# A change to a kernel

A Trainium2 kernel in raw Bass. Each change is traced through the code before it is run; then its result is given, and at the end why.

## The inputs

From the reference program:

~~~python
D_MODEL = 1024
BATCH = 1
SEQ = 512
DEPTH = 1
D_LRU = 1024
LRU_HEADS = 16
LRU_HEAD_DIM = D_LRU // LRU_HEADS
CONV_WIDTH = 4
LRU_C = 8.0
D_POOL = 512
POOL_WINDOWS = (2, 4, 8, 16)
POOL_GROUPS = len(POOL_WINDOWS)
POOL_GROUP_DIM = D_POOL // POOL_GROUPS
D_IN = 2 * D_LRU + D_POOL + 2 * D_MODEL
N_GROUPS = 4
EXPERTS_PER_GROUP = 8
N_EXPERTS = N_GROUPS * EXPERTS_PER_GROUP
TOP_K_EXPERT = 2
D_EXPERT = 512
EXPERT_BLOCK = 256
PLE_DIM = 256
EPS = 1e-6
kernel_name = "hybrid_rglru_pool_hmoe_ple"
_drawn_inputs = setup_inputs
def setup_inputs(seed: int = 0) -> dict:
    key = jax.random.key(seed)
    ks = jax.random.split(key, 32)
    L, D = DEPTH, D_MODEL
    nrm = lambda k, shape, scale: jax.random.normal(k, shape, jnp.float32) * scale
    a_lo, a_hi = 0.9 ** (1.0 / LRU_C), 0.999 ** (1.0 / LRU_C)
    a0 = jax.random.uniform(ks[9], (L, D_LRU), jnp.float32, a_lo, a_hi)
    return {
        "x": nrm(ks[0], (BATCH, SEQ, D), 1.0),
        "p": nrm(ks[1], (DEPTH, BATCH, SEQ, PLE_DIM), 1.0),
        "norm_mix_g": 1.0 + nrm(ks[2], (L, D), 0.05),
        "w_in": nrm(ks[3], (L, D, D_IN), D ** -0.5),
        "conv_w": nrm(ks[4], (L, CONV_WIDTH, D_LRU), CONV_WIDTH ** -0.5),
        "conv_b": nrm(ks[5], (L, D_LRU), 0.02),
        "w_rg": nrm(ks[6], (L, LRU_HEADS, LRU_HEAD_DIM, LRU_HEAD_DIM), LRU_HEAD_DIM ** -0.5),
        "b_rg": nrm(ks[7], (L, D_LRU), 0.02),
        "w_ig": nrm(ks[8], (L, LRU_HEADS, LRU_HEAD_DIM, LRU_HEAD_DIM), LRU_HEAD_DIM ** -0.5),
        "b_ig": nrm(ks[10], (L, D_LRU), 0.02),
        "lru_lambda": jnp.log(a0) - jnp.log1p(-a0),
        "w_pool": nrm(ks[11], (L, POOL_GROUPS, POOL_GROUP_DIM, POOL_GROUP_DIM), POOL_GROUP_DIM ** -0.5),
        "pool_scale": 1.0 + nrm(ks[12], (L, D_POOL), 0.05),
        "w_up_a": nrm(ks[13], (L, D_LRU, D), D_LRU ** -0.5),
        "w_up_b": nrm(ks[14], (L, D_POOL, D), D_POOL ** -0.5),
        "w_out": nrm(ks[15], (L, D, D), D ** -0.5),
        "norm_ffn_g": 1.0 + nrm(ks[16], (L, D), 0.05),
        "w_router_group": nrm(ks[17], (L, D, N_GROUPS), D ** -0.5),
        "b_router_group": nrm(ks[18], (L, N_GROUPS), 0.01),
        "w_router_expert": nrm(ks[19], (L, D, N_EXPERTS), D ** -0.5),
        "b_router_expert": nrm(ks[20], (L, N_EXPERTS), 0.01),
        "w_gate_e": nrm(ks[21], (L, N_EXPERTS, D, D_EXPERT), D ** -0.5),
        "w_up_e": nrm(ks[22], (L, N_EXPERTS, D, D_EXPERT), D ** -0.5),
        "w_down_e": nrm(ks[23], (L, N_EXPERTS, D_EXPERT, D), D_EXPERT ** -0.5),
        "norm_ple_g": 1.0 + nrm(ks[24], (L, D), 0.05),
        "w_ple": nrm(ks[25], (L, PLE_DIM, D), PLE_DIM ** -0.5),
        "w_ple_gate": nrm(ks[26], (L, D, D), D ** -0.5),
        "final_norm_g": 1.0 + nrm(ks[27], (D,), 0.05),
    }
def setup_inputs(seed=0):
    import zlib
    import numpy as np
    out = dict(_drawn_inputs(seed))
    spreads = {}
    factors = {'b_rg': 23.68,
     'b_ig': 17.827,
     'b_router_group': 3.137,
     'b_router_expert': 3.835,
     'norm_ple_g': 6.846}
    for name, (base, spread) in spreads.items():
        noise = np.random.default_rng([zlib.crc32(name.encode()), seed]).standard_normal(out[name].shape)
        drawn = base * np.exp(spread * noise) if base else spread * noise
        out[name] = __import__('jax').numpy.asarray(drawn.astype(out[name].dtype))
    for name, factor in factors.items():
        out[name] = (out[name] * factor).astype(out[name].dtype)
    return out
~~~

## The kernel

This version passes the check below. Parts that the changes do not touch are left out, as marked.

~~~python
from contextlib import ExitStack
import concourse.bass as bass
from concourse import mybir
ALU = mybir.AluOpType
ACT = mybir.ActivationFunctionType
AX = mybir.AxisListType
F32 = mybir.dt.float32
F32R = mybir.dt.float32r
BF16 = mybir.dt.bfloat16
I32 = mybir.dt.int32
U32 = mybir.dt.uint32
P = 128
EPS = 1e-6
LRU_C = 8.0
WINDOWS = (2, 4, 8, 16)
# ... lines 16 to 18 left out
SLOT = 4096
LEAD = 9
C = 64
BIG = 1e30
def build(nc, x, p, norm_mix_g, w_in, conv_w, conv_b, w_rg, b_rg, w_ig, b_ig, lru_lambda, w_pool, pool_scale,
          w_up_a, w_up_b, w_out, norm_ffn_g, w_router_group, b_router_group, w_router_expert, b_router_expert,
          w_gate_e, w_up_e, w_down_e, norm_ple_g, w_ple, w_ple_gate, final_norm_g, out):
    _, S, D = x.shape
    TT = S // P
    KD = D // P
    NX = conv_w.shape[2] // P
    NB = w_up_b.shape[1] // P
    NG = b_router_group.shape[1]
    NE = b_router_expert.shape[1]
# ... lines 33 to 36 left out
    NL = NG + NE
    HALF = D // 2
    FAR = 4096
    PAIRS = NE // 2
    TEAM = 4
    TEAMS = NE // TEAM
    assert NE % 4 == 0 and S == 512 and D == 1024
    loads = [(which, e) for which in range(2) for e in range(2)]
    for first in range(2, NE, 2):
# ... lines 46 to 58 left out
    for n, (kind, first, _) in enumerate(blocks):
# ... lines 60 to 66 left out
    with ctx:
# ... lines 68 to 76 left out
        PAD = WINDOWS[-1]
# ... lines 78 to 133 left out
        def xT(k):
            return (gain, junk)[k // 4][:, k % 4 * TEAM * C:(k % 4 + 1) * TEAM * C]
        def rows_high(i):
            return r2_r[:, i * D:(i + 1) * D].rearrange("p (k q) -> p k q", k=KD)
        def rows_low(i):
            return (r4_r[:, D:2 * D] if i == 0 else r1_r[:, (i - 1) * D:i * D]).rearrange("p (k q) -> p k q", k=KD)
        def h1_by_k(i):
            return h1[:, i, :].rearrange("p (q k) -> p k q", k=KD)
        h1_whole = ring[:, 0, :].rearrange("p (i d) -> p i d", i=TT)
        pick = sb("pick", [P, TT, TEAM, C], F32R)
# ... lines 144 to 157 left out
        before = sb("before", [P, P], BF16)
        ones = sb("ones", [P, P], BF16)
        iota = sb("iota", [P, C])
        fold = sb("fold", [P, NL])
        token = sb("token", [P, TT])
        rcount = sb("rcount", [P, PAD])
# ... lines 164 to 170 left out
        gain_col = sb("gain_col", [P, KD])
# ... lines 172 to 174 left out
        def by_expert(at):
            return at.rearrange("p (i e) -> p i e", i=TT)
        el = by_expert(sig[:, 0:TT * NE])
        cand = by_expert(sig[:, TT * NE:2 * TT * NE])
        routed = by_expert(sig[:, 2 * TT * NE:3 * TT * NE])
        oh1 = by_expert(sig[:, 3 * TT * NE:4 * TT * NE])
# ... lines 181 to 183 left out
        routed_bf = sb("routed_bf", [P, TT, NE], BF16)
        place = sb("place", [P, NE, TT])
        info = sb("info", [P, NE, TT, 3])
        rounds_i = sb("rounds_i", [P, 1], I32)
        row_base = sb("row_base", [P, 1])
# ... lines 189 to 194 stand in the diff
        x_back = [sem(f"x_back{i}") for i in range(TT)]
        small_in = sem("small_in")
        lru_in = sem("lru_in")
# ... lines 198 to 208 left out
        prm_ready = sem("prm_ready")
# ... lines 210 to 275 left out
        rows_low_ready = sem("rows_low_ready")
        pick_ready = sem("pick_ready")
        xT_psum = sem("xT_psum")
        xT_ready = sem("xT_ready")
# ... lines 280 to 327 left out
        def split_high(act, n, h):
            act.wait_ge(half_in[n % 2][h], 16 * sum(1 for m, g in halves if m <= n and m % 2 == n % 2 and g == h))
            nc.scalar.activation(high_half(n, h), whole_half(n, h), ACT.Copy).then_inc(high_ready, 1)
        def split_low(eng, api, n, h):
            eng.wait_ge(high_ready, halves.index((n, h)) + 1)
            api.tensor_tensor(low_half(n, h), whole_half(n, h), high_half(n, h),
                              ALU.subtract).then_inc(low_ready[low_engine[n, h]], 1)
        gate_steps = [(h, slice(k, k + KD // 2)) for h in range(2) for k in (0, KD // 2)]
        def gate_low(dve, step):
            h, ks = gate_steps[step]
            dve.wait_ge(pg_high_ready, step + 1)
            for k in range(ks.start, ks.stop):
                ins = nc.vector.scalar_tensor_tensor(out=gate_part("low", h)[:, k, :], in0=gate_part("whole", h)[:, k, :],
# ... lines 341 to 351 stand in the diff
        def wslot(n, k):
            return expert_slots[n % LEAD].rearrange("p (k f) -> p k f", k=k)
        wple = ring[:, 2, 0:KP * D].rearrange("p (k n) -> p k n", k=KP)
        p_rows = ring[:, 2, KP * D:KP * D + TT * KP * P].rearrange("p (i n) -> p i n", i=TT)
        pT = ring[:, 2, KP * D + TT * KP * P:KP * D + 2 * TT * KP * P].rearrange("p (k t) -> p k t", k=KP)
        def y_back(i, k):
            at = (2 * (i % 2) + k) * D
            return ring[:, 7 - 4 * (i // 2), at:at + D]
# ... lines 360 to 379 left out
        def _(sp):
# ... lines 381 to 384 left out
            def load_expert(n):
                which, e = loads[n]
# ... lines 387 to 391 left out
            def load_part(n, first, last, landed_):
                which, e = loads[n]
                src = (w_gate_e, w_up_e, w_down_e)[which][0, e].rearrange("(p k) n -> p (k n)", p=P)
                part = slice(first * SLOT // 4, last * SLOT // 4)
                sp.dma_start(expert_slots[n % LEAD][:, part], src[:, part]).then_inc(landed_, 16)
            def small_loads():
# ... lines 398 to 410 left out
                sp.dma_start(gain_col[:, :], norm_ffn_g[0].rearrange("(p k) -> p k", p=P)).then_inc(lru_in, 16)
# ... lines 412 to 415 left out
            for n, h in halves:
                kind, first, _ = blocks[n]
# ... lines 418 to 423 left out
                sp.dma_start(whole_half(n, h), dense(w, 4 * h, col0 + first * P)).then_inc(half_in[n % 2][h], 16)
# ... lines 425 to 439 left out
            def load_gate(step):
                h, ks = gate_steps[step]
                sp.dma_start(gate_part("whole", h)[:, ks, :], wg[:, ks, h * HALF:(h + 1) * HALF]).then_inc(pg_in[step], 16)
            rounds = sp.value_load(rounds_i[0:1, 0:1], min_val=1, max_val=S // C)
            final = sp.snap(rounds * PAIRS - PAIRS)
            with sp.Fori(0, rounds) as r:
                n0 = sp.snap(r * PAIRS)
                def wait_expert_read(n):
                    which, e = loads[n]
                    sp.wait_ge((gate_psum, gate_up_psum, y_psum)[which], n0 + (e // 2 + 1))
# ... lines 450 to 479 left out
                with sp.If(n0 < final):
                    for n in range(LEAD):
                        wait_expert_read(max(range(n, 3 * NE, LEAD)))
# ... lines 483 to 489 left out
                with sp.Else():
                    wait_expert_read(max(range(6, 3 * NE, LEAD)))
                    sp.dma_start(p_rows, p[0, 0].rearrange("(i p) n -> p i n", p=P)).then_inc(p_in, 16)
                    sp.dma_start(wple, w_ple[0].rearrange("(k p) n -> p k n", p=P)).then_inc(wple_in, 16)
                    wait_expert_read(max(range(8, 3 * NE, LEAD)))
                    load_gate(0)
            sp.wait_ge(row_free, rounds * PAIRS + 2)
# ... lines 497 to 503 left out
            sp.wait_ge(h1_restored, rounds * TT)
            sp.dma_start(final_gain, final_norm_g.partition_broadcast(P)).then_inc(final_gain_in, 16)
            for q in range(2 * TT - 1):
                i, h = (q // 2, q % 2) if q < 2 * TT - 2 else (TT - 1, 1)
                part = slice(h * HALF, (h + 1) * HALF)
                sp.wait_ge(final_ready, q + 1)
                sp.dma_start(out[0, i * P:(i + 1) * P, part], result(i)[:, part]).then_inc(stored, 16)
            sp.wait_ge(stored, 16 * 2 * TT)
        @block.gpsimd
        def _(pool):
            steps = 0
            def after(ins):
                nonlocal steps
                steps += 1
                ins.then_inc(pool_step, 1)
                pool.wait_ge(pool_step, steps)
# ... lines 520 to 525 left out
            nc.gpsimd.affine_select(out=ident[:, :], in_=ident[:, :], compare_op=ALU.not_equal, fill=1.0, base=0,
                                    pattern=[[-1, P]], channel_multiplier=1).then_inc(const_ready, 1)
            nc.gpsimd.memset(diag[:, :, :, :], 0.0).then_inc(zero_ready, 1)
# ... lines 529 to 535 stand in the diff
            nc.gpsimd.memset(row_base[:, :], float(FAR)).then_inc(const_ready, 1)
            pool.wait_ge(const_ready, 8)
            nc.gpsimd.memset(xbp[:, :, 0:PAD], 0.0).then_inc(pool_step, 1)
            nc.gpsimd.memset(wsum[:, :, 0:PAD], 0.0).then_inc(pool_step, 1)
# ... lines 540 to 542 left out
            after(nc.gpsimd.affine_select(out=fold[:, :], in_=fold[:, :], compare_op=ALU.not_equal, fill=1.0, base=0,
                                          pattern=[[-1, NL]], channel_multiplier=1))
            nc.gpsimd.affine_select(out=fold[:, :], in_=fold[:, :], compare_op=ALU.not_equal, fill=1.0, base=-64,
                                    pattern=[[-1, NL]], channel_multiplier=1).then_inc(fold_ready, 1)
# ... lines 547 to 552 left out
            pool.wait_ge(prm_ready, 2)
            for g, w in enumerate(WINDOWS):
# ... lines 555 to 565 left out
                nc.gpsimd.tensor_tensor(xbp[:, g, PAD:W], dst[:, PAD:W], xbp[:, g, PAD:W],
                                        ALU.subtract).then_inc(pooled, 1)
                pool.wait_ge(pooled, g + 1)
            low(5)
            for i in range(TT - 1):
                if i >= 1:
                    pool.wait_ge(rows_low_ready, i)
                rows_split(pool, nc.gpsimd, i)
            pool.wait_ge(rounds_ready, 1)
            rounds = pool.value_load(rounds_i[0:1, 0:1], min_val=1, max_val=S // C)
# ... lines 576 to 593 left out
        def _(act):
            steps = 0
            def after(ins):
                nonlocal steps
                steps += 1
                ins.then_inc(act_chain, 1)
                act.wait_ge(act_chain, steps)
            act.dma_start(gain[0:1, :], norm_mix_g[0:1, :]).then_inc(gain_in, 16)
            def norm(q, src):
                after(nc.scalar.activation(junk[:, :], src, ACT.Square, accum_out=ssq[:, q:q + 1]))
                nc.scalar.activation(std[:, q:q + 1], ssq[:, q:q + 1], ACT.Sqrt, bias=eps[:, 0:1],
                                     scale=1.0 / D).then_inc(std_done, 1)
            def copy_transposed(q, dst, banks):
# ... lines 607 to 609 left out
                nc.scalar.activation(dst_k, bank[banks[q % 4]][:, :].rearrange("p (k t) -> p k t", k=4),
                                     ACT.Copy).then_inc(ut_ready, 1)
# ... lines 612 to 624 left out
            nc.scalar.activation(spt[:, 1, :], spt[:, 0, :], ACT.Exp, scale=-1.0).then_inc(decay_exp, 1)
            act.wait_ge(lru_in, 16 * 11)
            nc.scalar.activation(diag_high, diag, ACT.Copy).then_inc(diag_high_ready, 1)
            split_high(act, 1, 0)
            def conv_tap(c):
# ... lines 630 to 634 left out
                nc.scalar.activation(xc[:, c % 4, :], bank[t % 4][:, :], ACT.Identity, bias=col(4, c),
                                     scale=tap(3, c)).then_inc(conv_base, 1)
            def xc_split(c):
# ... lines 638 to 640 left out
                nc.scalar.activation(xc_high(c), xc[:, c % 4, :], ACT.Copy).then_inc(xc_high_ready, 1)
# ... lines 642 to 658 left out
            def gelu(c):
# ... lines 660 to 666 left out
                nc.scalar.activation(gel[:, b, :], gel[:, b, :], ACT.Sigmoid, scale=GELU_SCALE).then_inc(gsig_ready, 1)
            def ha_split(c):
# ... lines 669 to 671 left out
                nc.scalar.activation(ha_high(c), ha[:, c, :], ACT.Copy).then_inc(ha_high_ready, 1)
            def pool_scaled(g):
                act.wait_ge(mixed, g + 1)
                nc.scalar.activation(hb_high[:, g, :], bank[4 + g][:, :], ACT.Copy,
                                     scale=prm[:, 8 * NX + g:8 * NX + g + 1]).then_inc(hb_ready, 1)
# ... lines 677 to 687 left out
            def merged_split(j):
                act.wait_ge(merged_sum, j + 1)
                nc.scalar.activation(merged_high[:, j, :], merged[:, j, :], ACT.Copy).then_inc(merged_high_ready, 1)
# ... lines 691 to 718 left out
            def row_norm(i):
                after(nc.scalar.activation(junk[:, :], h1[:, i, :], ACT.Square, accum_out=ssq[:, TT + i:TT + i + 1]))
                nc.scalar.activation(std[:, TT + i:TT + i + 1], ssq[:, TT + i:TT + i + 1], ACT.Sqrt, bias=eps[:, 0:1],
                                     scale=1.0 / D).then_inc(row_std_done, 1)
            def copy_row_half(i, h):
# ... lines 724 to 726 left out
                nc.scalar.activation(h1T(i)[:, 4 * h:4 * h + 4, :],
                                     bank[4 + (2 * i + h) % 3][:, :].rearrange("p (k t) -> p k t", k=4),
                                     ACT.Copy).then_inc(rows_ready, 1)
            def row_high(i):
                nc.scalar.activation(rows_high(i), h1_by_k(i), ACT.Copy).then_inc(rows_high_ready, 1)
            def copy_scores(i):
                act.wait_ge(scores_psum, i + 1)
                nc.scalar.activation(scoresT(i), bank[0][0:64 + NL, i * P:(i + 1) * P], ACT.Copy).then_inc(scores_ready, 1)
            def row_square(i, h):
                half = slice(h * HALF, (h + 1) * HALF)
                at = (2 - h) * TT + i
                return nc.scalar.activation(junk[:, i % 2 * HALF:(i % 2 + 1) * HALF], h1[:, i, half], ACT.Square, accum_out=ssq[:, at:at + 1])
            def second_half_norm(i):
                after(row_square(i, 1))
                nc.scalar.activation(std[:, TT + i:TT + i + 1], ssq[:, TT + i:TT + i + 1], ACT.Sqrt,
                                     bias=std[:, 2 * TT + i:2 * TT + i + 1], scale=1.0 / D).then_inc(row_std_done, 1)
# ... lines 743 to 745 left out
            after(nc.scalar.activation(std[:, 3 * TT - 2:3 * TT], ssq[:, 3 * TT - 2:3 * TT], ACT.Identity, bias=eps[:, 0:1],
                                       scale=1.0 / D))
# ... lines 748 to 764 left out
            nc.scalar.activation(hT[0:64 + NL, 1:3, :],
                                 bank[0][0:64 + NL, (TT - 2) * P:TT * P].rearrange("p (i t) -> p i t", i=2),
                                 ACT.Copy).then_inc(scores_ready, 1)
            row_high(TT - 1)
            act.wait_ge(gdiff_ready, 1)
# ... lines 770 to 775 stand in the diff
                                     scale=gain_col[:, k:k + 1]).then_inc(xT_ready, 1)
            def sigmoid(n0, m):
                act.wait_ge(factor_ready, n0 + (m + 1))
# ... lines 779 to 781 left out
                nc.scalar.activation(sig[:, :], bank[2][:, :], ACT.Sigmoid, scale=factor[:, m, 1:2]).then_inc(sig_ready, 1)
            def scale_y(n0, m):
                act.wait_ge(y_psum, n0 + (m + 1))
                act.wait_ge(row_free, n0 + (m + 1))
                nc.scalar.activation(yrow(m)[:, HALF:D], y_bank(m, 1)[:, :], ACT.Copy, scale=factor[:, m, 0:1]).then_inc(y_stored, 1)
# ... lines 787 to 796 stand in the diff
                        scale_y(n0, 2 * team - 1)
                    sigmoid(n0, 2 * team + 1)
                    if team == 0:
                        scale_y(n0, 0)
# ... lines 801 to 807 stand in the diff
            def gate_high(step):
                h, ks = gate_steps[step]
                act.wait_ge(pg_in[step], 16)
                for k in range(ks.start, ks.stop):
                    ins = nc.scalar.activation(gate_part("high", h)[:, k, :], gate_part("whole", h)[:, k, :], ACT.Copy,
                                               scale=ple_gain_col[:, k:k + 1])
                ins.then_inc(pg_high_ready, 1)
            def copy_ple(q):
                act.wait_ge(ple_psum, q + 1)
                nc.scalar.activation(ple[:, q // 2, (q % 2) * HALF:(q % 2 + 1) * HALF], ple_bank(q)[:, :],
                                     ACT.Copy).then_inc(ple_ready, 1)
            act.wait_ge(pT_psum, 1)
            nc.scalar.activation(pT[:, 0, :], bank[6][:, :], ACT.Copy).then_inc(pT0_ready, 1)
# ... lines 821 to 827 left out
            def gate_sigmoid(q):
# ... lines 829 to 834 left out
                nc.scalar.activation(psig[:, q % 2, 0:width], gate_bank(q)[:, 0:width], ACT.Sigmoid,
                                     scale=rstd[:, 2 * TT + i:2 * TT + i + 1]).then_inc(pg_sig, 1)
# ... lines 837 to 869 left out
            for q in [*range(TT, LAST - 1), LAST]:
# ... lines 871 to 881 left out
                nc.scalar.activation(std[:, n:n + 1], ssq[:, i:i + 1], ACT.Sqrt, bias=rstd[:, i:i + 1],
                                     scale=1.0 / D).then_inc(std_done, 1)
# ... lines 884 to 888 left out
        def _(dve):
            v = nc.vector
            steps = 0
            def after(ins):
                nonlocal steps
                steps += 1
                ins.then_inc(dve_chain, 1)
                dve.wait_ge(dve_chain, steps)
# ... lines 897 to 901 left out
            def uT_split(q, high=uT_high, low=uT_low):
                i, h = q // 2 % TT, q % 2
                dve.wait_ge(ut_ready, q + 1)
                part = slice(4 * h, 4 * h + 4), slice(i * P, (i + 1) * P)
                v.tensor_tensor(low[:, part[0], part[1]], bank[4 + q % 4][:, :].rearrange("p (k t) -> p k t", k=4),
                                high[:, part[0], part[1]], ALU.subtract).then_inc(ut_low, 1)
# ... lines 908 to 920 left out
            v.tensor_copy(prm[:, :], bank[3][:, 0:NV]).then_inc(prm_ready, 1)
            dve.wait_ge(prm_ready, 1)
# ... lines 923 to 927 left out
            after(v.tensor_scalar(spt[:, 3, :], spt[:, 1, :], 2.0, None, ALU.add))
            after(v.reciprocal(spt[:, 3, :], spt[:, 3, :]))
# ... lines 930 to 932 left out
            for odd in (13, 11, 9, 7, 5, 3):
                after(v.scalar_tensor_tensor(out=spt[:, 5, :], in0=spt[:, 5, :], scalar=1.0 / odd, in1=spt[:, 4, :],
                                             op0=ALU.add, op1=ALU.mult))
            after(v.scalar_tensor_tensor(out=spt[:, 5, :], in0=spt[:, 5, :], scalar=1.0, in1=spt[:, 3, :],
# ... lines 937 to 944 stand in the diff
                t = position["xa", c]
                z, y = bank[t % 4], xc[:, c % 4, :]
                dve.wait_ge(conv_base, c + 1)
                for d in (1, 2, 3):
                    ins = v.scalar_tensor_tensor(out=y[:, d:S], in0=z[:, 0:S - d], scalar=tap(3 - d, c), in1=y[:, d:S],
                                                 op0=ALU.mult, op1=ALU.add)
# ... lines 951 to 954 left out
            def xc_split(c):
# ... lines 956 to 958 left out
                v.tensor_tensor(xc_low(c), xc[:, c % 4, :], xc_high(c), ALU.subtract).then_inc(xc_low_ready, 1)
            def lru(c, meanwhile=None):
# ... lines 961 to 963 left out
                v.tensor_scalar(q, t, -1.0, 1.0, ALU.mult, ALU.add).then_inc(sqrt_free, 1)
# ... lines 965 to 973 left out
                v.tensor_tensor_scan(ha[:, c, :], a, t, 0.0, ALU.mult, ALU.add).then_inc(scan_done, 1)
# ... lines 975 to 985 left out
            def ha_split(c):
                dve.wait_ge(ha_high_ready, c + 1)
                v.tensor_tensor(ha_low[:, c, :], ha[:, c, :], ha_high(c), ALU.subtract).then_inc(ha_low_ready, 1)
            def pool_split(g):
                dve.wait_ge(hb_ready, g + 1)
                v.scalar_tensor_tensor(out=hb_low[:, g, :], in0=bank[4 + g][:, :],
                                       scalar=prm[:, 8 * NX + g:8 * NX + g + 1], in1=hb_high[:, g, :], op0=ALU.mult,
                                       op1=ALU.subtract).then_inc(hb_low_ready, 1)
            def merge_up(kind, j):
# ... lines 995 to 999 left out
                else:
# ... lines 1001 to 1003 left out
                    v.tensor_tensor(merged[:, j, :], merged[:, j, :], gate_a(j), ALU.add).then_inc(merged_sum, 1)
            def merged_split(j):
                dve.wait_ge(merged_high_ready, j + 1)
                v.tensor_tensor(merged_low[:, j, :], merged[:, j, :], merged_high[:, j, :],
                                ALU.subtract).then_inc(merged_low_ready, 1)
            def residual(q):
# ... lines 1010 to 1013 left out
                v.tensor_tensor(res, res, bank[t % 4][:, :], ALU.add).then_inc(h1_ready, 1)
# ... lines 1015 to 1027 left out
            def route(half, meanwhile=None):
                at = slice(2 * half, 2 * half + 2)
# ... lines 1030 to 1034 left out
                for i in range(2 * half, 2 * half + 2):
                    ins = v.scalar_tensor_tensor(out=el[:, i, :].rearrange("p (g e) -> p g e", g=NG),
                                                 in0=g4[:, 2, i, :].unsqueeze(2).to_broadcast([P, NG, PG]), scalar=-2 * BIG,
                                                 in1=lg[:, i, NG:NL].rearrange("p (g e) -> p g e", g=NG),
                                                 op0=ALU.mult, op1=ALU.add)
                after(ins)
                first_max(el[:, at, :], NE, t4[:, 2, at], t4[:, 3, at], cand[:, at, :], oh1[:, at, :])
                if meanwhile is not None:
                    residual(meanwhile)
                after(v.scalar_tensor_tensor(out=el[:, at, :], in0=oh1[:, at, :], scalar=-2 * BIG, in1=el[:, at, :],
                                             op0=ALU.mult, op1=ALU.add))
                first_max(el[:, at, :], NE, t4[:, 4, at], t4[:, 5, at], cand[:, at, :], oh2[:, at, :])
                v.tensor_tensor(routed_bf[:, at, :], oh1[:, at, :], oh2[:, at, :], ALU.add).then_inc(routed_ready, 1)
                v.tensor_tensor(routed[:, at, :], oh1[:, at, :], oh2[:, at, :], ALU.add).then_inc(routed_ready, 1)
            def find_places(half):
# ... lines 1050 to 1065 stand in the diff
                    merged_split(tiles[t - 1][1])
                if n + 1 >= FIRST_MERGE and low_engine.get((n + 1, t % 4)) == "vector":
                    split_low(dve, v, n + 1, t % 4)
# ... lines 1069 to 1088 left out
                if ("ua", 0) == (kind, c):
                    dve.wait_ge(lru_in, 16 * 11)
                    v.tensor_tensor(wrt[:, :, :], wrt[:, :, :], gain_col[:, :].unsqueeze(2).to_broadcast([P, KD, NL]),
# ... lines 1092 to 1102 left out
            for i in (TT - 2, TT - 1):
                dve.wait_ge(rows_psum, 2 * i + 2)
                dve.wait_ge(scores_psum, i - 1)
# ... lines 1106 to 1121 stand in the diff
            after(v.tensor_scalar(t4[:, 9, :], t4[:, 7, :], 1.0, None, ALU.add))
            after(v.tensor_tensor(t4[:, 9, :], t4[:, 9, :], t4[:, 8, :], ALU.mult))
            after(v.reciprocal(t4[:, 10, :], t4[:, 9, :]))
            after(v.tensor_tensor(t4[:, 11, :], t4[:, 10, :], t4[:, 7, :], ALU.mult))
            v.tensor_copy(info[:, :, :, 2], rstd[:, TT:2 * TT].unsqueeze(1).to_broadcast([P, NE, TT])).then_inc(info_made, 1)
            info_row = info[:, 0:NE, :, 0].rearrange("p e i -> p i e")
            info_gate = info[:, 0:NE, :, 1].rearrange("p e i -> p i e")
            after(v.tensor_tensor(cand[:, :, :], oh1[:, :, :], bc(t4[:, 10, :], NE), ALU.mult))
            after(v.tensor_tensor(el[:, :, :], oh2[:, :, :], bc(t4[:, 11, :], NE), ALU.mult))
            v.tensor_tensor(info_gate, cand[:, :, :], el[:, :, :], ALU.add).then_inc(info_made, 1)
            v.scalar_tensor_tensor(out=info_row, in0=oh2[:, :, :], scalar=float(S), in1=bc(token[:, :], NE),
                                   op0=ALU.mult, op1=ALU.add).then_inc(info_made, 1)
            def take_info(n0, m):
# ... lines 1135 to 1137 left out
                v.tensor_scalar(row_i[:, m:m + 1], got[:, 0:1], row_base[:, 0:1], None, ALU.add).then_inc(row_ready, 1)
# ... lines 1139 to 1153 left out
            def restore(n0, i):
                dve.wait_ge(gate_up_psum, n0 + PAIRS)
                v.tensor_tensor(h1_whole[:, i, :].rearrange("p (q k) -> p k q", k=KD), rows_high(i), rows_low(i),
                                ALU.add).then_inc(h1_restored, 1)
            dve.wait_ge(rounds_ready, 1)
            rounds = dve.value_load(rounds_i[0:1, 0:1], min_val=1, max_val=S // C)
            with dve.Fori(0, rounds) as r:
                n0 = dve.snap(r * PAIRS)
                for team in range(TEAMS):
                    take_info(n0, 2 * team)
                    take_info(n0, 2 * team + 1)
# ... lines 1165 to 1175 stand in the diff
                            copy_hT(n0, m)
                            for i in range(TT - 1):
                                restore(n0, i)
                        if m >= 1:
                            scale_y(n0, m - 1)
                        if m < PAIRS - 1:
                            copy_hT(n0, m)
                restore(n0, TT - 1)
                scale_y(n0, PAIRS - 1)
            dve.wait_ge(pT_psum, 1)
            v.tensor_copy(pT[:, 1, :], bank[7][:, :]).then_inc(pT1_ready, 1)
            dve.wait_ge(row_free, rounds * PAIRS + 1)
            dve.wait_ge(h1_restored, rounds * TT)
# ... lines 1189 to 1213 left out
            v.reciprocal(rstd[:, 2 * TT:3 * TT], std[:, 2 * TT:3 * TT]).then_inc(h2_rstd_ready, 1)
# ... lines 1215 to 1217 left out
            for q, (i, col0, width) in enumerate(gate_parts):
# ... lines 1219 to 1222 left out
                v.tensor_tensor(h1[:, i, cols], h1[:, i, cols], psig[:, q % 2, 0:width], ALU.add).then_inc(h3_ready, 1)
                if q == TT - 1:
                    dve.wait_ge(half_square, TT)
                    v.tensor_scalar(rstd[:, 0:TT], ssq[:, 3 * TT:4 * TT], 1.0 / D, EPS, ALU.mult,
                                    ALU.add).then_inc(half_bias, 1)
# ... lines 1228 to 1234 left out
                if q == LAST - 1:
                    dve.wait_ge(half_square, TT + 1)
                    dve.wait_ge(half_bias, 1)
                    v.scalar_tensor_tensor(out=rstd[:, i:i + 1], in0=ssq[:, TT:TT + 1], scalar=1.0 / D, in1=rstd[:, i:i + 1],
                                           op0=ALU.mult, op1=ALU.add).then_inc(half_bias, 1)
                elif q >= TT:
# ... lines 1241 to 1248 left out
                    for g in range(2):
                        if (q, g) == (LAST, 0):
                            continue
                        part = slice(g * HALF, (g + 1) * HALF)
                        v.scalar_tensor_tensor(out=result(i)[:, part], in0=h1[:, i, part], scalar=rstd[:, n:n + 1],
                                               in1=final_gain[:, part], op0=ALU.mult, op1=ALU.mult).then_inc(final_ready, 1)
        @block.tensor
        def _(pe):
            def mm(*a, **k):
                return nc.tensor.matmul(*a, **k)
# ... lines 1259 to 1272 left out
            def keep_busy(products, spare=3):
                for _ in range(products):
                    mm(bank[spare][:, 0:P], ones[:, :], before[:, :], start=True, stop=True)
            pe.wait_ge(gain_in, 16)
            for h in range(2):
                mm(bank[h][:, :], ones_row, gain[0:1, h * HALF:(h + 1) * HALF], start=True, stop=True).then_inc(vec_psum, 1)
# ... lines 1279 to 1298 left out
            def mix(g):
# ... lines 1300 to 1302 left out
                mm(bank[4 + g][:, :], wpool[:, g, :], xbp[:, g, PAD:W], start=True, stop=True).then_inc(mixed, 1)
# ... lines 1304 to 1372 left out
            for t, (kind, c) in enumerate(tiles[:LAST_BLOCK]):
                if t == 3:
                    pe.wait_ge(prm_ready, 1)
# ... lines 1376 to 1408 left out
            def gather_k(dst, k, i, parts=(rows_high, rows_low), **flags):
                for part in parts:
                    ins = mm(dst[:, k % 2 * TEAM * C:(k % 2 + 1) * TEAM * C],
                             part(i)[:, k, :],
# ... lines 1413 to 1418 stand in the diff
                        ins = gather_k(bank[4 + k // 2], k, i, start=(i == 0), stop=(i == TT - 1))
                    if k % 2 == 1:
                        ins.then_inc(xT_psum, 1)
            def gather_info(m):
                for i in range(TT):
                    for e in (2 * m, 2 * m + 1):
                        ins = mm(bank[5][e % 2 * C:(e % 2 + 1) * C, m % 2 * 4:m % 2 * 4 + 3], pick[:, i, e % TEAM, :].bitcast(F32),
                                 info[:, e, i, :], start=(i == 0), stop=(i == TT - 1))
                ins.then_inc(info_psum, 1)
# ... lines 1428 to 1434 stand in the diff
                if which == 0 and m >= 1:
                    pe.wait_ge(gated, n0 + m)
# ... lines 1437 to 1444 stand in the diff
                                 start=(k == 0), stop=(k == KD - 1))
                    if (m, which, k) in ((0, 0, KD // 4 - 1), (0, 0, KD // 2 - 1), (0, 1, KD // 2 - 1)):
                        ins.then_inc(part_used, 1)
# ... lines 1448 to 1460 stand in the diff
                    if k in pieces:
                        pe.wait_ge(last_part[pieces[k]], r * 32 + 32)
                    if k == {PAIRS - 2: 2, PAIRS - 1: 3}.get(m, 0):
                        for e in experts:
                            wait_landed(r, load_of[2, e])
                    for h in range(2):
                        for e in experts:
                            ins = mm(y_bank(m, h)[e % 2 * C:(e % 2 + 1) * C, :], hidden_T(m)[:, k, e % 2 * C:(e % 2 + 1) * C],
                                     wslot(load_of[2, e], KF)[:, k, h * HALF:(h + 1) * HALF], start=(k == 0), stop=(k == KF - 1))
                ins.then_inc(y_psum, 1)
            def transpose_hidden(n0, m):
                pe.wait_ge(hidden_ready, n0 + (m + 1))
                for k in range(KF):
# ... lines 1474 to 1486 stand in the diff
            transpose_h1(TT - 2)
            places(0)
# ... lines 1489 to 1493 left out
            keep_busy(4)
            rounds = pe.alloc_register("rounds_of_pe")
# ... lines 1496 to 1560 stand in the diff
                    ins = nc.tensor.transpose(bank[6 + k][:, i * P:(i + 1) * P], p_rows[:, i, k * P:(k + 1) * P], ident[:, :])
            ins.then_inc(pT_psum, 1)
            def transpose_h2(i):
                pe.wait_ge(h2_ready, i + 1)
                for h in range(2):
# ... lines 1566 to 1568 left out
                    for k in range(4):
                        ins = nc.tensor.transpose(bank[4 + q % 4][:, k * P:(k + 1) * P], h1_by_k(i)[:, 4 * h + k, :], ident[:, :])
# ... lines 1571 to 1579 left out
            def ple_gate(q):
                i, col0, width = gate_parts[q]
                h, at = col0 // HALF, slice(col0 % HALF, col0 % HALF + width)
# ... lines 1583 to 1589 left out
                for g in range(2):
                    ks = range(g * KD // 2, (g + 1) * KD // 2)
# ... lines 1592 to 1605 left out
            pe.wait_ge(y_stored, rounds * NE + 2)
            pe.wait_ge(row_ready, rounds * PAIRS)
# ... lines 1608 to 1639 left out
~~~

## The check

Each version is built for the chip and then run in the instruction-level simulator with its race detector on. The run must end, and the outputs must be finite and agree with the reference within bounds. A version can fail by a data race, a semaphore race, a deadlock, NaN or inf, wrong values, a read of memory that it has not written, or a refusal by the build. The simulator fills memory that was never written with NaN and refuses most reads of bytes that still belong to an earlier tile.

## Change 1, to the kernel above

~~~diff
--- before.py
+++ after.py
@@ -189,6 +189,9 @@
         row_i = sb("row_i", [P, PAIRS], U32)
         factor = sb("factor", [P, PAIRS, 2])
         bank = [ctx.enter_context(nc.psum_tensor(f"bank{b}", [P, 512], F32)) for b in range(8)]
+        GATHERED = KD // 2 * (TEAMS + 1)
+        def first_bank(pair, k):
+            return bank[4 + 2 * pair + k // 4][:, k % 4 * 2 * C:(k % 4 + 1) * 2 * C]
         def y_bank(m, h):
             return bank[h if m < PAIRS - 1 else 4 + h]
         x_in = [sem(f"x_in{i}") for i in range(TT)]
@@ -341,11 +344,12 @@
                                                      scalar=ple_gain_col[:, k:k + 1], in1=gate_part("high", h)[:, k, :],
                                                      op0=ALU.mult, op1=ALU.subtract)
             ins.then_inc(pg_low_ready, 1)
-        def rows_split(eng, api, i):
+        def rows_split(eng, api, i, ks=slice(0, KD)):
             eng.wait_ge(rows_high_ready, i + 1)
             if i >= 1:
                 eng.wait_ge(rows_psum, 2 * i)
-            api.tensor_tensor(rows_low(i), h1_by_k(i), rows_high(i), ALU.subtract).then_inc(rows_low_ready, 1)
+            api.tensor_tensor(rows_low(i)[:, ks, :], h1_by_k(i)[:, ks, :], rows_high(i)[:, ks, :],
+                              ALU.subtract).then_inc(rows_low_ready, 1)
         def lows_at(n, h):
             at = [x for x in halves if low_engine[x] == low_engine[n, h]]
             return low_ready[low_engine[n, h]], at.index((n, h)) + 1
@@ -529,7 +533,7 @@
             nc.gpsimd.affine_select(out=before[:, :], in_=before[:, :], compare_op=ALU.is_gt, fill=0.0, base=0,
                                     pattern=[[1, P]], channel_multiplier=-1).then_inc(const_ready, 1)
             nc.gpsimd.memset(ones[:, :], 1.0).then_inc(const_ready, 1)
-            nc.gpsimd.iota(iota[:, :], pattern=[[1, C]], base=0, channel_multiplier=0,
+            nc.gpsimd.iota(iota[:, :], pattern=[[1, C]], base=1, channel_multiplier=0,
                            allow_small_or_imprecise_dtypes=True).then_inc(const_ready, 1)
             nc.gpsimd.iota(token[:, :], pattern=[[P, TT]], base=-FAR, channel_multiplier=1,
                            allow_small_or_imprecise_dtypes=True).then_inc(const_ready, 1)
@@ -770,6 +774,11 @@
             nc.scalar.activation(g4[:, 3, :, :], g4[:, 0, :, :], ACT.Exp).then_inc(gexp_ready, 1)
             act.wait_ge(ediff_ready, 1)
             nc.scalar.activation(t4[:, 7, :], t4[:, 6, :], ACT.Exp).then_inc(eexp_ready, 1)
+            def copy_first_xT(at, pair, k):
+                act.wait_ge(xT_psum, at + (pair * KD // 2 + 2 * (k // 4) + 2))
+                experts = slice(pair * 2 * C, (pair + 1) * 2 * C)
+                nc.scalar.activation(xT(k)[:, experts], first_bank(pair, k), ACT.Copy,
+                                     scale=gain_col[:, k:k + 1]).then_inc(xT_ready, 1)
             def copy_xT(at, k):
                 act.wait_ge(xT_psum, at + (k // 2 + 1))
                 nc.scalar.activation(xT(k), bank[4 + k // 2][:, k % 2 * TEAM * C:(k % 2 + 1) * TEAM * C], ACT.Copy,
@@ -787,10 +796,13 @@
             rounds = act.alloc_register("rounds_of_act")
             with act.Fori(0, rounds) as r:
                 n0 = act.snap(r * PAIRS)
+                gathered = act.snap(r * GATHERED)
                 for k in range(KD):
-                    copy_xT(n0 * 2, k)
+                    copy_first_xT(gathered, 0, k)
                 act.wait_ge(rounds_ready, 1)
                 act.reg_load(rounds, rounds_i[0:1, 0:1])
+                for k in range(KD):
+                    copy_first_xT(gathered, 1, k)
                 for team in range(TEAMS):
                     sigmoid(n0, 2 * team)
                     if team >= 1:
@@ -801,7 +813,7 @@
                     if team < TEAMS - 1:
                         act.wait_ge(gate_up_psum, n0 + (2 * team + 2))
                         for k in range(KD):
-                            copy_xT(n0 * 2 + KD // 2 * (team + 1), k)
+                            copy_xT(gathered + KD // 2 * (team + 2), k)
                     if team >= 1:
                         scale_y(n0, 2 * team)
                 scale_y(n0, PAIRS - 1)
@@ -937,8 +949,7 @@
                                          op0=ALU.add, op1=ALU.mult))
             v.scalar_tensor_tensor(out=decay[:, :], in0=spt[:, 5, :], scalar=-LRU_C, in1=spt[:, 2, :],
                                    op0=ALU.mult, op1=ALU.add).then_inc(decay_ready, 1)
-            after(v.tensor_scalar(rcount[:, :], iota[:, 0:PAD], 1.0, None, ALU.add))
-            v.reciprocal(rcount[:, :], rcount[:, :]).then_inc(prm_ready, 1)
+            v.reciprocal(rcount[:, :], iota[:, 0:PAD]).then_inc(prm_ready, 1)
             dve.wait_ge(diag_high_ready, 1)
             v.tensor_tensor(diag_low, diag, diag_high, ALU.subtract).then_inc(diag_low_ready, 1)
             def conv(c):
@@ -1050,16 +1061,15 @@
                 at = slice(2 * half, 2 * half + 2)
                 dve.wait_ge(places_psum, half + 1)
                 dve.wait_ge(routed_ready, 2 * half + 2)
-                after(v.scalar_tensor_tensor(out=cand[:, at, :],
+                after(v.scalar_tensor_tensor(out=place[:, 0:NE, at].rearrange("p e i -> p i e"),
                                              in0=bank[2][:, 2 * half * NE:2 * (half + 1) * NE].rearrange("p (i e) -> p i e", i=2),
                                              scalar=1.0, in1=routed[:, at, :], op0=ALU.add, op1=ALU.mult))
-                after(v.tensor_scalar(place[:, 0:NE, at].rearrange("p e i -> p i e"), cand[:, at, :], -1.0, None, ALU.add))
-                make_pick(0, at)
-            def make_pick(team, at=slice(0, TT)):
+            def make_pick(team, at=slice(0, TT), first=0, last=TEAM):
                 n = at.stop - at.start
-                where = place[:, TEAM * team:TEAM * (team + 1), at].rearrange("p e i -> p i e")
-                v.tensor_tensor(pick[:, at, :, :], iota[:, :].unsqueeze(1).unsqueeze(1).to_broadcast([P, n, TEAM, C]),
-                                where.unsqueeze(3).to_broadcast([P, n, TEAM, C]), ALU.is_equal).then_inc(pick_ready, 1)
+                where = place[:, TEAM * team + first:TEAM * team + last, at].rearrange("p e i -> p i e")
+                v.tensor_tensor(pick[:, at, first:last, :],
+                                iota[:, :].unsqueeze(1).unsqueeze(1).to_broadcast([P, n, last - first, C]),
+                                where.unsqueeze(3).to_broadcast([P, n, last - first, C]), ALU.is_equal).then_inc(pick_ready, 1)
             for t, (kind, c) in enumerate(tiles):
                 n = t // 4
                 if t >= 1 and tiles[t - 1][0] == "ua":
@@ -1106,16 +1116,20 @@
                 v.tensor_copy(h1T(i)[:, 4:8, :],
                               bank[4 + (2 * i + 1) % 3][:, :].rearrange("p (k t) -> p k t", k=4)).then_inc(last_rows_ready, 1)
             find_places(0)
+            make_pick(0, slice(0, 2))
             row_rstd(TT - 2)
             row_rstd(TT - 1)
             route(1)
             v.tensor_tensor(g4[:, 0, :, :], lg[:, :, 0:NG], bc(t4[:, 0, :], NG), ALU.subtract).then_inc(gdiff_ready, 1)
             v.tensor_tensor(t4[:, 6, :], t4[:, 4, :], t4[:, 2, :], ALU.subtract).then_inc(ediff_ready, 1)
             find_places(1)
+            make_pick(0, slice(2, TT), 0, 2)
             dve.wait_ge(rows_low_ready, TT - 1)
-            rows_split(dve, v, TT - 1)
+            rows_split(dve, v, TT - 1, slice(0, KD // 2))
+            rows_split(dve, v, TT - 1, slice(KD // 2, KD))
             after(v.tensor_reduce(t4[:, 0, 0:1], bank[2][:, 4 * NE:5 * NE], AX.X, ALU.max))
             v.tensor_scalar(rounds_i[:, :], t4[:, 0, 0:1], 1.0 / C, 0.5 - 0.5 / C, ALU.mult, ALU.add).then_inc(rounds_ready, 1)
+            make_pick(0, slice(2, TT), 2, TEAM)
             dve.wait_ge(gexp_ready, 1)
             after(v.tensor_reduce(t4[:, 8, :], g4[:, 3, :, :], AX.X, ALU.add))
             dve.wait_ge(eexp_ready, 1)
@@ -1165,11 +1179,14 @@
                     if team == TEAMS - 1:
                         v.tensor_scalar(place[:, :, :], place[:, :, :], -float(C), None, ALU.add).then_inc(next_round, 1)
                         dve.wait_ge(next_round, r + 1)
+                    if team == 0:
+                        dve.wait_ge(xT_psum, r * GATHERED + KD)
                     if team < TEAMS - 1:
                         make_pick(team + 1)
                     else:
                         make_pick(0, slice(0, 2))
-                        make_pick(0, slice(2, TT))
+                        make_pick(0, slice(2, TT), 0, 2)
+                        make_pick(0, slice(2, TT), 2, TEAM)
                     for m in (2 * team, 2 * team + 1):
                         make_hidden(n0, m)
                         if m == PAIRS - 1:
@@ -1413,6 +1430,12 @@
                              pick[:, i, :, :].rearrange("p e c -> p (e c)"), start=flags["start"] and part is rows_high,
                              stop=flags["stop"] and part is rows_low)
                 return ins
+            def gather_first(pair, k, i, parts=(rows_high, rows_low), stop=False):
+                for part in parts:
+                    ins = mm(first_bank(pair, k), part(i)[:, k, :],
+                             pick[:, i, 2 * pair:2 * pair + 2, :].rearrange("p e c -> p (e c)"),
+                             start=(i == 0 and k % 4 == 0 and part is rows_high), stop=(stop and k % 4 == 3 and part is rows_low))
+                return ins
             def gather():
                 for k in range(KD):
                     for i in range(TT):
@@ -1428,7 +1451,7 @@
             def wait_landed(r, n):
                 first, round_ = landed(n)
                 pe.wait_ge(slot_full[n % LEAD], r * round_ + first)
-            def gate_or_up(r, n0, m, which, midway=None):
+            def gate_or_up(r, n0, x0, m, which, midway=None):
                 experts = (2 * m, 2 * m + 1)
                 for e in experts:
                     wait_landed(r, load_of[which, e])
@@ -1437,8 +1460,8 @@
                 if which == 1 and m >= 1:
                     pe.wait_ge(hT_ready, n0 + m)
                 for k in range(KD):
-                    if which == 0 and m % 2 == 0:
-                        pe.wait_ge(xT_ready, n0 * 4 + (4 * m + k + 1))
+                    if which == 0 and (m % 2 == 0 or m == 1):
+                        pe.wait_ge(xT_ready, x0 + ((0, KD)[m] if m < 2 else 4 * m + KD) + k + 1)
                     for e in experts:
                         w = wslot(load_of[which, e], KD)
                         ins = mm(bank[2 + which][e % 2 * C:(e % 2 + 1) * C, :], xT(k)[:, e % TEAM * C:(e % TEAM + 1) * C], w[:, k, :],
@@ -1448,13 +1471,13 @@
                     if midway and k == KD // 2 - 1:
                         midway()
                 ins.then_inc(gate_up_psum if which else gate_psum, 1)
-            def down(r, n0, m):
+            def down(r, n0, x0, m):
                 experts = (2 * m, 2 * m + 1)
                 pe.wait_ge(hT_ready, n0 + (m + 1))
                 if m < PAIRS - 1:
                     pe.wait_ge(y_stored, n0 * 2 + (2 * m + 2))
                 else:
-                    pe.wait_ge(xT_ready, n0 * 4 + KD * TEAMS)
+                    pe.wait_ge(xT_ready, x0 + 2 * GATHERED)
                     pe.wait_ge(row_ready, n0 + PAIRS)
                 pieces = {PAIRS - 2: {0: 0}, PAIRS - 1: {0: 1, 2: 2}}.get(m, {})
                 for k in range(KF):
@@ -1474,13 +1497,13 @@
                     ins = nc.tensor.transpose(bank[3][:, k * P:(k + 1) * P], sig[:, :].rearrange("p (q k) -> p k q", k=KF)[:, k, :],
                                               ident[:, :])
                 ins.then_inc(hT_psum, 1)
-            def team_info(n0, team):
-                pe.wait_ge(xT_ready, n0 * 4 + (KD * team + KD))
+            def team_info(n0, x0, team):
+                pe.wait_ge(xT_ready, x0 + KD * (team + 2))
                 pe.wait_ge(row_ready, n0 + 2 * team)
                 gather_info(2 * team)
                 gather_info(2 * team + 1)
             def gather_next(r, n0, team):
-                pe.wait_ge(pick_ready, r * (TEAMS + 1) + (team + 3))
+                pe.wait_ge(pick_ready, r * (TEAMS + 2) + (team + 4))
                 pe.wait_ge(row_ready, n0 + (2 * team + 2))
                 gather()
             pe.wait_ge(const_ready, 8)
@@ -1496,65 +1519,73 @@
             with pe.Fori(0, rounds) as r:
                 n0 = pe.snap(r * PAIRS)
                 pe.wait_ge(y_stored, n0 * 2 + 2)
-                pe.wait_ge(pick_ready, r * (TEAMS + 1) + 1)
+                x0 = pe.snap(r * (2 * GATHERED))
+                pe.wait_ge(pick_ready, r * (TEAMS + 2) + 1)
                 pe.wait_ge(rows_high_ready, 2)
                 pe.wait_ge(rows_low_ready, 2)
-                for k in range(KD):
-                    for i in range(2):
-                        gather_k(bank[4 + k // 2], k, i, start=(i == 0 and k % 2 == 0), stop=False)
-                keep_busy(4)
+                for pair in range(2):
+                    for k in range(KD):
+                        for i in range(2):
+                            gather_first(pair, k, i)
                 places(1)
                 keep_busy(12)
-                pe.wait_ge(pick_ready, r * (TEAMS + 1) + 2)
+                pe.wait_ge(pick_ready, r * (TEAMS + 2) + 2)
                 pe.wait_ge(rows_high_ready, TT)
                 pe.wait_ge(rows_low_ready, TT - 1)
                 for k in range(KD):
-                    gather_k(bank[4 + k // 2], k, TT - 2, start=False, stop=False)
-                    gather_k(bank[4 + k // 2], k, TT - 1, (rows_high,), start=False, stop=False)
-                pe.wait_ge(rows_low_ready, TT)
+                    gather_first(0, k, TT - 2)
+                    gather_first(0, k, TT - 1, (rows_high,))
                 for k in range(KD):
-                    ins = gather_k(bank[4 + k // 2], k, TT - 1, (rows_low,), start=False, stop=(k % 2 == 1))
-                    if k % 2 == 1:
-                        ins.then_inc(xT_psum, 1)
+                    if k % 4 == 0:
+                        pe.wait_ge(rows_low_ready, TT + k // 4)
+                    ins = gather_first(0, k, TT - 1, (rows_low,), stop=True)
+                    if k % 4 == 3:
+                        ins.then_inc(xT_psum, 2)
                 pe.wait_ge(rounds_ready, 1)
-                gate_or_up(r, n0, 0, 0)
+                gate_or_up(r, n0, x0, 0, 0)
                 pe.wait_ge(info_made, 3)
                 pe.wait_ge(y_stored, n0 * 2 + 2)
                 gather_info(0)
                 gather_info(1)
-                gate_or_up(r, n0, 0, 1)
-                gate_or_up(r, n0, 1, 0, midway=lambda: transpose_hidden(n0, 0))
-                gate_or_up(r, n0, 1, 1)
-                down(r, n0, 0)
+                pe.wait_ge(pick_ready, r * (TEAMS + 2) + 3)
+                for k in range(KD):
+                    gather_first(1, k, TT - 2)
+                    ins = gather_first(1, k, TT - 1, stop=True)
+                    if k % 4 == 3:
+                        ins.then_inc(xT_psum, 2)
+                gate_or_up(r, n0, x0, 0, 1)
+                gate_or_up(r, n0, x0, 1, 0, midway=lambda: transpose_hidden(n0, 0))
+                gate_or_up(r, n0, x0, 1, 1)
+                down(r, n0, x0, 0)
                 pe.reg_load(rounds, rounds_i[0:1, 0:1])
                 gather_next(r, n0, 0)
                 transpose_hidden(n0, 1)
                 for team in range(1, TEAMS):
                     last = team == TEAMS - 1
                     if team >= 2:
-                        team_info(n0, team)
+                        team_info(n0, x0, team)
                         transpose_hidden(n0, 2 * team - 1)
-                    gate_or_up(r, n0, 2 * team, 0)
+                    gate_or_up(r, n0, x0, 2 * team, 0)
                     if last:
                         keep_busy(24, 7)
                     if team == 1:
-                        team_info(n0, team)
-                    gate_or_up(r, n0, 2 * team, 1)
+                        team_info(n0, x0, team)
+                    gate_or_up(r, n0, x0, 2 * team, 1)
                     if not last:
                         gather_next(r, n0, team)
-                    down(r, n0, 2 * team - 1)
+                    down(r, n0, x0, 2 * team - 1)
                     transpose_hidden(n0, 2 * team)
-                    gate_or_up(r, n0, 2 * team + 1, 0)
+                    gate_or_up(r, n0, x0, 2 * team + 1, 0)
                     if last:
                         keep_busy(24, 7)
-                    gate_or_up(r, n0, 2 * team + 1, 1)
+                    gate_or_up(r, n0, x0, 2 * team + 1, 1)
                     if not last:
-                        down(r, n0, 2 * team)
+                        down(r, n0, x0, 2 * team)
                 transpose_hidden(n0, PAIRS - 1)
-                down(r, n0, PAIRS - 2)
-                down(r, n0, PAIRS - 1)
+                down(r, n0, x0, PAIRS - 2)
+                down(r, n0, x0, PAIRS - 1)
             rounds = pe.value_load(rounds_i[0:1, 0:1], min_val=1, max_val=S // C)
-            pe.wait_ge(xT_ready, rounds * (KD * TEAMS))
+            pe.wait_ge(xT_ready, rounds * (2 * GATHERED))
             pe.wait_ge(p_in, 16)
             for i in range(TT):
                 for k in range(KP):
~~~

### Trace

1. Hunks in order.
 - `GATHERED` and `first_bank` (banks 4 to 7, 128-column pieces) are added.
 - `rows_split` gains `ks`.
 - `iota` base goes 0 to 1.
 - ACT gains `copy_first_xT` and new `xT_psum` offsets.
 - `rcount` becomes a direct reciprocal of `iota`.
 - `find_places` writes `place` directly, and `make_pick` takes `first`/`last` and moves out of it.
 - DVE has three initial picks, two halves of `rows_split(3)`, an added `xT_psum` wait and three picks at the wrap.
 - PE gets `gather_first`, `x0` and new `xT_ready` and `pick_ready` counts. It gathers pair 1 for `i` 2 and 3 after `gather_info(1)`, and the loop's `keep_busy(4)` goes.

2. Constants: KD=8, TT=4, NE=32, PAIRS=16, TEAMS=8, C=64, so `GATHERED` = 4*9 = 36. `xT_psum` per round: pair 0 gives 2+2, pair 1 gives 2+2, seven `gather()` calls give 4 each, 8+28 = 36. `xT_ready` per round: 8+8+7*8 = 72 = `2 * GATHERED`. Both agree.

3. Ranks. Old `place` was rank, or -1 when unrouted. New `(bank + 1) * routed` gives rank+1, or 0. `iota` is now 1..64, so rank 0 hits slot 0 and 0 hits nothing. After `-float(C)`, rank 64 becomes 1 and unrouted becomes -64, still unmatched. `rcount` = 1/iota[0:16] = 1/1..1/16, the earlier values. `prm_ready` still rises once there, so pool's wait for 2 holds. `token` has its own iota. Other users of `iota` or `place` could stand in left-out lines; none is printed.

4. Operands of the new `place` write: output [P,2,32] stepped in SBUF, in0 from PSUM bank 2, in1 `routed`: one PSUM tensor input, which is legal. The write sits in `after`, so `make_pick` reads finished data. The pick pieces for `i` 2..3 have shape [P,2,2,64] on the output and both broadcasts, and `n` is 2. All of `pick` is covered: i 0..1 whole, i 2..3 experts 0..1, i 2..3 experts 2..3.

5. `pick_ready` counts. Three come before the loop. Per round, seven `make_pick(team + 1)` plus three at the wrap are 10 = `TEAMS + 2`. Team 0's `gather_next` waits r*10+4, the fourth pick; team 6 waits r*10+10. At r=1 the start waits 11, 12 and 13, which are the three wrap picks.

6. Does PE read a pick too early? First gathers use i 0,1 after count 1. Pair 0 with i 2,3 uses experts 0..1 after count 2. But `gather_info(1)` reads experts 2,3 for i 2,3, and it precedes the wait for count 3. In round 0, `pe.wait_ge(info_made, 3)` stands before it. The three `info_made` increments follow the third `make_pick` on DVE, with several `after` waits between. The Vector queue is strict FIFO, and the Trainium skill says the next op starts only once the pipe empties. Round 0 is ordered.

7. At r=1, `info_made` is already 3, so that line no longer helps. `pe.wait_ge(y_stored, n0 * 2 + 2)` asks for 34. The end-of-kernel total `rounds * NE + 2` shows 32 per round over an initial 2, so 34 needs every round 0 store, including DVE's `scale_y(n0, PAIRS - 1)`. That comes after the wrap picks on DVE. Ordered in later rounds too.

8. Overwriting `pick`. Pair 1 for `i` 2 and 3 is now gathered after the info products, so `take_info` alone no longer protects it. The added `dve.wait_ge(xT_psum, r * GATHERED + KD)` asks 8, the last pair 1 product. For teams 1 to 7 the info products come after the gather, so `take_info` covers both; its wait line is left out.

9. PSUM accumulation. In bank 4, only k=0, i=0, high carries `start`. It clears the bank; k=1..3 then overwrite where bits are clear and later products add. Bank 5 starts at k=4, banks 6 and 7 likewise for pair 1. Between the halves PE writes bank 2 (`places`, gate), bank 3 (`keep_busy`), banks 4 and 5 (pair 0) and bank 5 (info). None clears 6 or 7, so pair 1's partial sums survive. `stop` falls on k=3 and k=7 low, the last product of each bank.

10. Does info in bank 5 destroy pair 0's k=4..7? `gate_or_up(.., 0, 0)` waits `xT_ready` x0+1..x0+8 before the info products, so all eight copies have completed. During pair 1, ACT reads bank 6 only after 6 and bank 7 after 8, while PE is past each. DVE reads bank 5 then. No collision.

11. Banks at loop entry: the old gather also opened all of banks 4 to 7 at this place, after the same waits. The tile copies on DVE precede pick 1. `places(1)` writes bank 2 after the pick 1 wait, behind the DVE read of `find_places(0)`; gate writes bank 2 after `rounds_ready`, behind the counts read.

12. `xT` use. ACT waits at+2, 4 for pair 0 and 6, 8 for pair 1. m=1 waits x0+9..16; m=2 waits 17..24; m=14 waits 65..72. `copy_xT` for team 0 waits gathered+9..12, and team 6 waits up to 36. Pair 1 copies write columns 128..255 while gate m=0 reads 0..127. Round 1's copies follow an `xT_psum` beyond all earlier PE reads, and matmuls complete in order. `team_info` for team 1 asks 24, so bank 5 is read out; the last `down` asks 72 for banks 4 and 5. `gather_next(0)` follows m=1's wait for 16, so banks 6 and 7 are free.

13. `rows_split(3)` twice: pool gives 3, DVE waits for 3, then gives 4 and 5. PE asks `TT + k // 4` = 4 for k<4 and 5 for k≥4, matching the slices 0..3 and 4..7.

14. Cycle search. ACT's pair 1 copies wait for PE, which needs pair 0 copies, `info_made` and pick 3. DVE needs only `gexp_ready` and `eexp_ready`, issued by ACT before its loop. DVE's wait for 8 needs no later DVE work. The pair 1 gather stands before ACT's first `sigmoid`, whose `factor` comes from `take_info`. No cycle appears. `sig` holds the routing tables, and that `factor_ready` wait keeps ACT off them until DVE has finished.

15. Increment of 2 on a matmul: the Trainium skill's overview lists compute semaphores as rising by 1. Whether the builder refuses 2 is not shown; the count itself is consistent. This remains a small build risk.

16. Weighing: no certain fault was found. The riskiest access is `gather_info(1)` reading the third pick before its own wait, closed by `pe.wait_ge(info_made, 3)` in round 0 and by the `y_stored` wait afterwards. A pass is forecast, with residual doubt from left-out lines and the increment of 2.

Verdict before the run: it passes the check (chance of passing: 85 in 100).

### Result

The version passed the check. It also gave the right result on a Trainium2 chip.

## Why change 1 passed

A near version failed with a data race:

~~~text
RaceCondition: Single-core race (core 0)
WRITE(pick) without proper synchronization with prior op READ(pick) which is PE instruction #1693, but this WRITE is only synchronized with PE instructions through #1675.
Prior Instruction I-4663 :  PE Matmult out=[dt.float32@bank7_set:[[512, 128], [1, 128]]] in=[dt.float32r@pick_set+640:[[1024, 128], [1, 128]], dt.float32r@r1_rounded0_57_set+1536:[[4096, 128], [1, 128]]] start_tensor_calc=False stop_tensor_calc=False tile_size=(128, 128) tile_position=(0, 0) 
[cut]
~~~

From that version to this one:

~~~diff
--- before.py
+++ after.py
@@ -1180,4 +1180,6 @@
                         v.tensor_scalar(place[:, :, :], place[:, :, :], -float(C), None, ALU.add).then_inc(next_round, 1)
                         dve.wait_ge(next_round, r + 1)
+                    if team == 0:
+                        dve.wait_ge(xT_psum, r * GATHERED + KD)
                     if team < TEAMS - 1:
                         make_pick(team + 1)
~~~

The change moves the second pair's gather for `i` 2 and 3 behind `gather_info(0)` and `gather_info(1)`. Before, every reader of `pick` for team 0 stood ahead of those info products or was one of them, so an info wait covered them. Now 32 later matmuls still read `pick`, while `make_pick(team + 1)` overwrites it. `dve.wait_ge(xT_psum, r * GATHERED + KD)` asks for 8 in a round. That is 2+2 from pair 0 and 2+2 from pair 1, so it is met only at the last pair 1 product.

The near version lacks only that wait. Its message names a `WRITE(pick)` against a PE read at `pick_set+640`. As 2*256+128, that is `i` 2, experts 2 and 3. The bank is `bank7` and the other operand sits at 1536 = 1024+4*128, so it is the `rows_low` product for `k` 4. It is the 18th matmul after the info products, and 1675+18 = 1693, so #1675 is likely the last product of `gather_info(1)`. The writer is likely team 0's `make_pick(1)`; the message does not name the line.

The rule comes from the message and the code: a write must be ordered behind the last reader, and the info count proves only the readers before it.

The trace in hindsight. Step 8 decided it: the wait for 8 guards pair 1's reads of `pick`. It rests in part on the `take_info` wait, which is left out.

Step 6, "the next op starts only once the pipe empties", is false as an ordering ground: the Trainium skill's VectorE page says an op that is not held starts earlier and that the DRAIN is no visibility fence. The `after` waits between the third pick and `info_made` carry the order.

Step 14, "DVE needs only `gexp_ready` and `eexp_ready`", is false: before the loop DVE also waits on `places_psum`, `rows_high_ready`, `rows_psum` and `rows_low_ready`. `places(1)` stands before PE's wait for pick 2, so no cycle follows.

Step 14's `factor_ready` point rests on left-out lines. The result settles step 15's doubt about an increment of 2.

To carry over. When matmuls that read a shared buffer move behind the product whose semaphore used to release that buffer, check that the overwriting engine is ordered behind the last moved reader, for instance by a wait on a count that it or a later matmul raises.
